# A change to a kernel

A Trainium2 kernel in Tile. Each change is traced through the code before it is run; then its result is given, and at the end why.

## The reference

~~~python
import jax, jax.numpy as jnp
from jax import lax
import numpy as np
D_MODEL = 1024
BATCH = 1
SEQ = 2048
DEPTH = 2
CHUNK = 64
PLE_DIM = 256
N_A = DEPTH // 2
N_B = DEPTH - N_A
POOL_WINDOWS = (2, 4, 8, 16)
N_POOL_GROUPS = len(POOL_WINDOWS)
POOL_GROUP_DIM = D_MODEL // N_POOL_GROUPS
POOL_WMAX = max(POOL_WINDOWS)
SB_HEADS = 16
SB_HEAD_DIM = D_MODEL // SB_HEADS
SB_SCALE = SB_HEAD_DIM ** -0.5
Q_BLOCK = 128
EPS = 1e-6
kernel_name = "yoco_pool_stickbreaking_hybrid"
def rms_norm(x, g):
    xf = x.astype(jnp.float32)
    y = xf * lax.rsqrt(jnp.mean(xf * xf, axis=-1, keepdims=True) + EPS)
    return (y * g.astype(jnp.float32)).astype(x.dtype)
def pool_mixer(h, w_in, w_group, scale, w_out):
    B, S, _ = h.shape
    u, z = jnp.split(h @ w_in, 2, axis=-1)
    u = u.reshape(B, S, N_POOL_GROUPS, POOL_GROUP_DIM)
    uf = u.astype(jnp.float32)
    cs = jnp.cumsum(uf, axis=1)
    cs_ext = jnp.pad(cs, ((0, 0), (POOL_WMAX, 0), (0, 0), (0, 0)))
    pos1 = jnp.arange(1, S + 1)
    means = []
    for g, w in enumerate(POOL_WINDOWS):
        lo = cs_ext[:, POOL_WMAX - w: POOL_WMAX - w + S, g]
        cnt = jnp.minimum(pos1, w).astype(jnp.float32)[None, :, None]
        means.append((cs[:, :, g] - lo) / cnt)
    pooled = (jnp.stack(means, axis=2) - uf).astype(h.dtype)
    mixed = jnp.einsum('bsgc,gcd->bsgd', pooled, w_group).reshape(B, S, D_MODEL) * scale
    return (mixed * jax.nn.silu(z)) @ w_out
def split_heads(t):
    B, S, _ = t.shape
    return t.reshape(B, S, SB_HEADS, SB_HEAD_DIM).transpose(0, 2, 1, 3)
def stick_breaking_attention(q, k, v):
    S = q.shape[2]
    outs = []
    for blk in range(S // Q_BLOCK):
        t0 = blk * Q_BLOCK
        L = t0 + Q_BLOCK
        logits = jnp.einsum('bhtd,bhsd->bhts', q[:, :, t0:L], k[:, :, :L]).astype(jnp.float32) * SB_SCALE
        t_idx = t0 + jnp.arange(Q_BLOCK)[:, None]
        s_idx = jnp.arange(L)[None, :]
        mask = s_idx < t_idx
        log_keep = jnp.where(mask, jax.nn.log_sigmoid(-logits), 0.0)
        later = lax.cumsum(log_keep, axis=log_keep.ndim - 1, reverse=True) - log_keep
        log_a = jax.nn.log_sigmoid(logits) + later
        a = jnp.where(mask, jnp.exp(log_a), 0.0)
        outs.append(jnp.einsum('bhts,bhsd->bhtd', a.astype(v.dtype), v[:, :, :L]))
    return jnp.concatenate(outs, axis=2)
def setup_inputs(seed: int = 0) -> dict:
    key = jax.random.key(seed)
    ks = jax.random.split(key, 20)
    D, C = D_MODEL, POOL_GROUP_DIM
    f32 = jnp.float32
    def nrm(k, shape, fan_in, gain=1.0):
        return jax.random.normal(k, shape, f32) * (gain * fan_in ** -0.5)
    def gain(k, shape):
        return 1.0 + 0.05 * jax.random.normal(k, shape, f32)
    return {
        "x": jax.random.normal(ks[0], (BATCH, SEQ, D), f32),
        "p": jax.random.normal(ks[1], (DEPTH, BATCH, SEQ, PLE_DIM), f32),
        "a_norm": gain(ks[2], (N_A, D)),
        "a_w_in": nrm(ks[3], (N_A, D, 2 * D), D),
        "a_w_group": nrm(ks[4], (N_A, N_POOL_GROUPS, C, C), C),
        "a_scale": gain(ks[5], (N_A, D)),
        "a_w_out": nrm(ks[6], (N_A, D, D), D, 0.5),
        "kv_norm": gain(ks[7], (D,)),
        "w_kv": nrm(ks[8], (D, 2 * D), D),
        "k_norm": gain(ks[9], (SB_HEAD_DIM,)),
        "b_norm": gain(ks[10], (N_B, D)),
        "b_w_in": nrm(ks[11], (N_B, D, 2 * D), D),
        "b_q_norm": gain(ks[12], (N_B, SB_HEAD_DIM)),
        "b_w_out": nrm(ks[13], (N_B, D, D), D, 0.5),
        "ple_w": nrm(ks[14], (DEPTH, PLE_DIM, D), PLE_DIM, 0.5),
        "ple_gate_w": nrm(ks[15], (DEPTH, D, D), D),
    }
def reference(x, p, a_norm, a_w_in, a_w_group, a_scale, a_w_out, kv_norm, w_kv, k_norm,
              b_norm, b_w_in, b_q_norm, b_w_out, ple_w, ple_gate_w):
    B, S, _ = x.shape
    k_sh = v_sh = None
    for i in range(DEPTH):
        if i < N_A:
            h = rms_norm(x, a_norm[i])
            x = x + pool_mixer(h, a_w_in[i], a_w_group[i], a_scale[i], a_w_out[i])
        else:
            j = i - N_A
            if j == 0:
                kv_in = rms_norm(x, kv_norm)
                k_all, v_all = jnp.split(kv_in @ w_kv, 2, axis=-1)
                k_sh = rms_norm(split_heads(k_all), k_norm)
                v_sh = split_heads(v_all)
            h = rms_norm(x, b_norm[j])
            q, z = jnp.split(h @ b_w_in[j], 2, axis=-1)
            q = rms_norm(split_heads(q), b_q_norm[j])
            o = stick_breaking_attention(q, k_sh, v_sh)
            o = o.transpose(0, 2, 1, 3).reshape(B, S, D_MODEL)
            x = x + (o * jax.nn.silu(z)) @ b_w_out[j]
        x = x + (p[i] @ ple_w[i]) * jax.nn.sigmoid(x @ ple_gate_w[i])
    return x
_drawn_inputs = setup_inputs
def setup_inputs(seed=0):
    import zlib
    import numpy as np
    out = dict(_drawn_inputs(seed))
    spreads = {}
    factors = {'a_norm': 3.169,
     'a_scale': 4.426,
     'kv_norm': 6.002,
     'k_norm': 8.0,
     'b_norm': 5.954,
     'b_q_norm': 8.0}
    for name, (base, spread) in spreads.items():
        noise = np.random.default_rng([zlib.crc32(name.encode()), seed]).standard_normal(out[name].shape)
        drawn = base * np.exp(spread * noise) if base else spread * noise
        out[name] = __import__('jax').numpy.asarray(drawn.astype(out[name].dtype))
    for name, factor in factors.items():
        out[name] = (out[name] * factor).astype(out[name].dtype)
    return out
~~~

## The kernel

This version passes the check below. Parts that the changes do not touch are left out, as marked.

~~~python
import itertools
from contextlib import ExitStack
import concourse.bass as bass
import concourse.tile as tile
from concourse import mybir
from concourse._compat import with_exitstack
from concourse.masks import make_identity
F32 = mybir.dt.float32
F32R = mybir.dt.float32r
AF = mybir.ActivationFunctionType
ALU = mybir.AluOpType
AX = mybir.AxisListType
P = 128
D = 1024
S = 2048
KT = D // P
NH = 16
HD = 64
PLE = 256
W5 = 512
NSUB = S // W5
EPS = 1e-6
WIN = (2, 4, 8, 16)
STEPS = 22
HALO = 16
def f(ap):
    return ap.bitcast(F32)
@with_exitstack
def trunk_kernel(ctx, tc, x, xt, pt0, wut, cols, heads, zin, grp, aout, agate, aple,
                 bq, kv, bz, bout, bgate, bple, outt):
    nc = tc.nc
    V, A, G, T = nc.vector, nc.scalar, nc.gpsimd, nc.tensor
    cp = ctx.enter_context(tc.tile_pool(name="cp", bufs=1))
    dram = ctx.enter_context(tc.tile_pool(name="dram", bufs=1, space=bass.MemoryType.DRAM))
    ident = cp.tile([P, P], F32, name="ident")
    make_identity(nc, ident)
    ones = cp.tile([P, 1], F32, name="ones")
    V.memset(ones, 1.0)
    neghalf = cp.tile([P, 8], F32, name="neghalf")
    V.memset(neghalf, -0.5)
    rcnt = cp.tile([P, 4, HALO], F32, name="rcnt")
# ... lines 42 to 45 left out
    g_a = cp.tile([P, KT], F32, name="g_a")
    gains = cp.tile([P, 3 * KT], F32, name="gains")
    g_s, g_b, g_kv = (gains[:, i * KT : (i + 1) * KT] for i in range(3))
    gqk = cp.tile([P, 1], F32, name="gqk")
    r2all = cp.tile([P, NSUB, 4], F32, name="r2all")
    r2s = [r2all[:, s, :] for s in range(NSUB)]
    x2d = [[dram.tile([P, W5], F32, name=f"x2d{s}_{o}") for o in range(KT)] for s in range(NSUB)]
    x2p = [[dram.tile([P, 2, W5], F32, name=f"x2p{s}_{o}") for o in range(KT)] for s in range(NSUB - 1)]
    zd = [[dram.tile([P, W5], F32, name=f"zd{s}_{o}") for o in range(KT)] for s in range(NSUB)]
    qd = [[dram.tile([P, 2, W5], F32, name=f"qd{s}_{m}") for m in range(NH // 2)] for s in range(NSUB)]
    kd = [[dram.tile([P, 2, W5], F32, name=f"kd{s}_{m}") for m in range(NH // 2)] for s in range(NSUB)]
    vd = [[dram.tile([8, P, 4, P], F32, name=f"vd{s}_{b}") for b in range(2)] for s in range(NSUB)]
    ve = [[dram.tile([4, W5], F32, name=f"ve{s}_{b}") for b in range(2)] for s in range(NSUB)]
    wod = [dram.tile([P, 2, 2, 4, P], F32, name=f"wod{o}") for o in range(KT)]
    wgd = [dram.tile([P, 2, 2, 4, P], F32, name=f"wgd{o}") for o in range(KT)]
    wzd = [dram.tile([P, 2, 2, 4, P], F32, name=f"wzd{o}") for o in range(KT)]
    wld = [dram.tile([P, 2, 2, P], F32, name=f"wld{o}") for o in range(KT)]
    def rsqrt_mean(out_ap, ss, n, pool, tag):
        w = ss.shape[-1]
        ms = pool.tile([P, w], F32, tag=tag + "ms", name="ms")
        G.tensor_scalar(out=ms, in0=ss, scalar1=1.0 / n, scalar2=EPS, op0=ALU.mult, op1=ALU.add)
        G.tensor_tensor(out=out_ap, in0=ms, in1=neghalf[:, 0:w], op=ALU.pow)
    state = {"w": 0, "first": True, "raw": 0, "u": 0, "d": 0, "pin": True, "mid": None}
    split_once = {}
    pend = []
    def queue(**io_):
        ins = nc.sync.dma_start(**io_)
        if state["pin"]:
            tc.keep_in_program_order(ins)
        return ins
    def stored_late():
        now, pend[:] = list(pend), []
        for fn in now:
            fn()
    class Weights:
        def __init__(self, src, kts, c0, n, gain=None, kept=None, stay=lambda ins: ins):
            self.src, self.c0, self.n, self.gain, self.kept, self.stay = src, c0, n, gain, kept, stay
            self.kk = min(W5 // n, kts)
            self.units, self.raws = [], {}
            self.k0s = list(range(0, kts, self.kk))
        def part(self, half):
            return self.k0s if len(self.k0s) <= 4 and not half else self.k0s[4 * half : 4 * half + 4]
        def reread(self):
            if (self.kept, self.c0, 0) in split_once and not self.units:
                for k0 in self.part(0):
                    state["u"] += 1
                    self.units.append(wp[state["u"] % 2].tile([P, 2, self.kk, self.n], F32R, tag="wpair", name="wpair"))
                    queue(out=f(self.units[-1]), in_=split_once[self.kept, self.c0, k0])
        def fetch(self, half=0):
            for k0 in self.part(half):
                if (self.kept, self.c0, k0) in split_once:
                    continue
                state["raw"] += 1
                if state["raw"] % 3:
                    raw = io.tile([P, self.kk, self.n], F32, tag="io", name="wraw")
                else:
                    raw = wraw.tile([P, self.kk, self.n], F32, tag="wraw", name="wraw")
                queue(out=raw, in_=self.src[self.c0 // self.n, k0 // self.kk])
                self.raws[k0] = raw
        def convert(self, half=0):
            kk, n, gain, kept, c0 = self.kk, self.n, self.gain, self.kept, self.c0
            self.reread()
            for k0 in self.part(half):
# ... lines 109 to 111 left out
                pr = wp[state["u"] % 2].tile([P, 2, kk, n], F32R, tag="wpair", name="wpair")
# ... lines 113 to 125 left out
                if kept is not None:
                    d = split_once[kept, c0, k0] = dram.tile([P, 2, kk, n], F32, name=f"{kept}_{c0}_{k0}")
                    pend.append(lambda d=d, pr=pr: queue(out=d, in_=f(pr)))
    def wst(units, kt, hl, c0, n=P):
        kk = units[0].shape[2]
        return units[kt // kk][:, hl, kt % kk, c0 : c0 + n]
    def product(pss_, units, acts, c0s, order=None, beside=(), begin=True, end=True):
        beside = iter(beside)
        order = order or range(len(acts))
        for kt in order:
# ... lines 136 to 148 left out
    io = ctx.enter_context(tc.tile_pool(name="io", bufs=10))
    act = ctx.enter_context(tc.tile_pool(name="act", bufs=18))
    wboth = ctx.enter_context(tc.tile_pool(name="wboth", bufs=6))
    psboth = ctx.enter_context(tc.tile_pool(name="psboth", bufs=2, space=bass.MemoryType.PSUM))
    def pair(nm):
        return act.tile([P, 2, W5], F32R, tag="act", name=nm)
    def load_q(c, h):
        qa = io.tile([P, W5], F32R, tag="io", name="qa")
        qb = io.tile([P, W5], F32R, tag="io", name="qb")
        rows = qd[c][h // 2][h % 2 * HD : (h % 2 + 1) * HD]
        for l in range(2):
            nc.sync.dma_start(out=f(qa)[l * HD : (l + 1) * HD], in_=rows[:, l])
            nc.sync.dma_start(out=f(qb)[(1 - l) * HD : (2 - l) * HD], in_=rows[:, l])
        return qa, qb
    def load_k(kc, h):
        kk = io.tile([P, W5], F32R, tag="io", name="kk")
        rows = kd[kc][h // 2][h % 2 * HD : (h % 2 + 1) * HD]
        for l in range(2):
            nc.sync.dma_start(out=f(kk)[l * HD : (l + 1) * HD], in_=rows[:, l])
        return kk
    def load_v(kc, h):
        vv = io.tile([P, 4, P], F32R, tag="io", name="vv")
        nc.sync.dma_start(out=f(vv), in_=vd[kc][h // 8][h % 8])
        return vv
    def stored(src):
        units = []
        for u in [src[:, 0], src[:, 1]] if len(src.shape) == 5 else [src]:
            pr = wboth.tile([P, 2, u.shape[2], P], F32R, tag="wpair", name="wpair")
            nc.sync.dma_start(out=f(pr), in_=u)
            units.append(pr)
        return units
    early = {"v": [], "s": []}
    with ExitStack() as st:
        wraw = st.enter_context(tc.tile_pool(name="wraw", bufs=3))
        wpair = st.enter_context(tc.tile_pool(name="wpair", bufs=6))
        wp = (wpair, wboth)
        t2 = st.enter_context(tc.tile_pool(name="t2", bufs=2))
        psd = st.enter_context(tc.tile_pool(name="psd", bufs=4, space=bass.MemoryType.PSUM))
        pst = st.enter_context(tc.tile_pool(name="pst", bufs=2, space=bass.MemoryType.PSUM))
        def dense():
            state["d"] += 1
            return (psd if state["d"] % 3 else psboth).tile([P, W5], F32, tag="psd", name="psd")
        def turned():
            return pst.tile([P, 4, P], F32, tag="pst", name="pst")
        def tmp(nm):
            return t2.tile([P, W5], F32, tag="tmp", name=nm, bufs=8)
        hp = st.enter_context(tc.tile_pool(name="hp", bufs=1))
        halo = [[hp.tile([P, HALO], F32, name=f"halo{o}_{i}") for i in range(2)] for o in range(KT)]
        for o in range(KT):
            V.memset(halo[o][0], 0.0)
        def bcast(r, nm, rb=None):
            ps = turned()
            for j in range(4):
                ins = T.transpose(ps[:, j, :], r[:, j : j + 1].to_broadcast([P, P]), ident)
                if j == 0:
                    tc.keep_in_program_order(ins)
            if rb is None:
                rb = t2.tile([P, W5], F32, tag="rb", name="rb" + nm, bufs=1)
            A.copy(out=rb, in_=ps.rearrange("q j t -> q (j t)"))
            return rb
        def split(pr, src, lo):
            A.copy(out=pr[:, 0], in_=src)
            lo.tensor_tensor(out=pr[:, 1], in0=src, in1=f(pr[:, 0]), op=ALU.subtract)
        lag = []
        late = []
        def settle():
            while late:
                late.pop(0)()
        chunk = [{"zs": {}, "m": {}, "fold": {}} for _ in range(NSUB)]
        def load_x(s, q):
            xs = chunk[s].setdefault("xs", [])
            for o in (2 * q, 2 * q + 1):
                xin = io.tile([P, W5], F32, tag="io", name="xin")
                where = dict(out=xin, in_=xt[o * P : (o + 1) * P, s * W5 : (s + 1) * W5])
                if s or o:
                    queue(**where)
                else:
                    tc.keep_in_program_order(nc.scalar.dma_start(**where))
                xs.append(xin)
        def load_tokens(s, q):
            xn = pair("xn") if s else t2.tile([P, 2, W5], F32R, tag="t4", name="xn", bufs=4)
            xn = f(xn).rearrange("q e n -> q (e n)")
            t0 = s * W5 + q * P
            queue(out=xn, in_=x[0, t0 : t0 + P, :])
            chunk[s].setdefault("xn", []).append(xn)
        def prep(s):
            stay = (lambda ins: ins) if s else tc.keep_in_program_order
            xs, col = chunk[s]["xs"], chunk[s].setdefault("x", [])
            parts = t2.tile([P, 4], F32, tag="parts", name="parts")
            def squares(q):
                xn = chunk[s]["xn"][q]
                stay(A.activation(out=xn, in_=xn, func=AF.Square, accum_out=parts[:, q : q + 1]))
            def norm():
                r = t2.tile([P, 4], F32, tag="rx", name="rx")
                rsqrt_mean(r, parts, D, t2, "x")
                chunk[s]["r"] = r
            def all_squares():
                for q in range(4):
                    squares(q)
                    if q == 3:
                        norm()
                    yield
            if not s:
                chunk[0]["squares"] = all_squares()
            for o in range(KT):
                low = (lambda: None) if s else first_weights(o)
                pr = pair("xp")
                stay(A.copy(out=pr[:, 0], in_=xs[o]))
# ... lines 257 to 265 left out
        def load_first(g):
            wz0["c0"] = D + g * 256
            tc.keep_in_program_order(nc.scalar.dma_start(out=g_a, in_=cols[:, 0:KT]))
            for q in range(4):
                raw = (wraw if q < 3 else io).tile([P, 2, 256], F32, tag="wraw" if q < 3 else "io", name="wraw")
                queue(out=raw, in_=zin[4 + g, q])
                wz0["raw"].append(raw)
                load_x(0, q)
                if not q:
                    wz0["gs"] = load_gains()
        def first_weights(o):
            q, j = o // 2, o % 2
            raw, ga = wz0["raw"][q], g_a[:, o : o + 1]
            if not j:
                state["u"] += 1
                wz0["pair"].append(wp[state["u"] % 2].tile([P, 2, 2, 256], F32R, tag="wpair", name="wpair"))
# ... lines 282 to 284 left out
            def low():
                tc.keep_in_program_order(
                    V.scalar_tensor_tensor(out=pr[:, 1, j], in0=raw[:, j], scalar=ga, in1=f(pr[:, 0, j]),
                                           op0=ALU.mult, op1=ALU.subtract))
            def store():
                d = split_once["wi", wz0["c0"], 2 * q] = dram.tile([P, 2, 2, 256], F32, name=f"wz0_{q}")
                queue(out=d, in_=f(pr))
            if j:
                late.append(store)
            return low
        def first_beside():
            raws, wg = chunk[0]["fold"].pop(3)
            lead, folded = prep(0), fold(3, raws, wg)
            next(lead)
            next(lead)
            def behind():
                for kt in range(KT):
                    next(lead, None)
                    if kt == 4:
                        maps[3].convert()
                        wg.extend(maps[3].units)
                    if kt > 2:
                        next(folded, None)
                    if kt == 7:
                        maps[2].convert()
                    yield
                yield from folded
            return behind()
        def load_fold(g):
            raws = []
            wg = []
            for ct in range(2):
                raw = f(pair("uraw")).rearrange("q e n -> q (e n)")
                c0 = g * 256 + ct * P
                queue(out=raw, in_=wut[c0 : c0 + P, :])
                raws.append(raw)
            if g < 3:
                maps[g] = Weights(grp[g], 2, 0, 256, stay=tc.keep_in_program_order)
                maps[g].fetch()
            return raws, wg
        def fold(g, raws, wg):
            units = chunk[0].setdefault("wu", {})[g] = []
            wts = []
            stay = tc.keep_in_program_order
            def across(i):
                wt = pair("wt")
                src = raws[i % 2][:, i // 2 * W5 : (i // 2 + 1) * W5]
                stay(A.copy(out=wt[:, 0], in_=src))
                stay(V.tensor_tensor(out=wt[:, 1], in0=src, in1=f(wt[:, 0]), op=ALU.subtract))
                wts.append(wt)
            def mapped(i):
# ... lines 336 to 345 left out
                pr = wp[state["u"] % 2].tile([P, 2, 2, 256], F32R, tag="wpair", name="wpair")
# ... lines 347 to 352 left out
                d = split_once["wi", g * 256, 2 * i] = dram.tile([P, 2, 2, 256], F32, name=f"wu_{g}_{i}")
                pend.append(lambda: queue(out=d, in_=f(pr)))
            for i in range(4):
                across(i)
# ... lines 357 to 362 left out
        def turning(g):
            chunk[0]["fold"][g] = folded = fold(g, *chunk[0]["fold"][g])
            for kt in range(KT):
                if kt == 2:
                    maps[g].convert()
                if 2 < kt < 7:
                    next(folded)
                yield
        def second_beside(g):
            folded = chunk[0]["fold"].pop(g)
            if g == 2:
                folded = fold(g, *folded)
            for kt in range(KT):
                if g == 2 or kt > 3:
                    next(folded, None)
                if g == 2:
                    next(chunk[0]["squares"], None)
                yield
        def run_z(s, g, wz):
            ck = chunk[s]
            beside = ()
            if not s and g == 3:
                beside = first_beside()
                wz = wz0["pair"]
            elif not s and g:
                beside = turning(g - 1)
            pss2 = [dense(), dense()]
            product(pss2, wz, ck["x"], (0, P), range(KT), beside)
            settle()
            if not s and g == 3:
                ck["z3"] = pss2
                return
            if "rb" not in ck:
                ck["rb"] = bcast(ck["r"], "x")
            gate_of(ck, g, pss2)
        def gate_of(ck, g, pss2):
            zs = []
            for k in range(2):
                zr, sg = tmp("zr"), tmp("sg")
                V.tensor_tensor(out=zr, in0=pss2[k], in1=ck["rb"], op=ALU.mult)
                A.activation(out=sg, in_=zr, func=AF.Sigmoid)
                G.tensor_tensor(out=zr, in0=zr, in1=sg, op=ALU.mult)
                zs.append(zr)
            ck["zs"][g] = zs
        def run_u(s, g, wu):
            ck, win = chunk[s], WIN[g]
            pss2 = [dense(), dense()]
            product(pss2, wu or ck["wu"].pop(g), ck["x"], (0, P), None, second_beside(g - 1) if g and not s else ())
            if "z3" in ck:
                ck["rb"] = bcast(ck["r"], "x")
                gate_of(ck, g, ck.pop("z3"))
            for k in range(2):
                o = 2 * g + k
                ub = t2.tile([P, HALO + W5], F32, tag="ub", name="ub", bufs=2)
# ... lines 417 to 420 left out
                while sh < win:
                    nx = t2.tile([P, HALO + W5], F32, tag="us", name="us", bufs=2)
# ... lines 423 to 429 left out
                if s == 0:
                    t0 = t2.tile([P, HALO], F32, tag="t0", name="t0", bufs=1)
# ... lines 432 to 438 left out
                else:
                    split(pr, po, V)
        def whole(prs, nm):
            ts = []
            for pr in prs:
                ts.append(tmp(nm))
                G.tensor_tensor(out=ts[-1], in0=f(pr[:, 0]), in1=f(pr[:, 1]), op=ALU.add)
            return ts
        def run_o(s, b, wo):
            ck = chunk[s]
            ts = whole(ck["x"][2 * b : 2 * b + 2], "ta")
            pss2 = [dense(), dense()]
            if b < 2:
                product(pss2, wo, ck["m"], (0, P), [6, 7, 4, 5, 2, 3], end=False)
                if not b:
                    ck["o"] = pss2, wo, ts
                    return
                for (pss2, wo, ts), b in ((ck.pop("o"), 0), ((pss2, wo, ts), 1)):
                    product(pss2, wo, ck["m"], (0, P), [0, 1], begin=False)
                    residual(s, ts, pss2)
# ... lines 459 to 461 left out
        def residual(s, ts, pss2):
            ck = chunk[s]
            for t, ps in zip(ts, pss2):
                V.tensor_tensor(out=t, in0=ps, in1=t, op=ALU.add)
            for t in ts:
                pr = pair("x1")
                split(pr, t, V)
                ck.setdefault("x1", []).append(pr)
        def load_p(s):
            col = []
            for k in range(2):
                pin = io.tile([P, W5], F32, tag="io", name="pin")
                queue(out=pin, in_=pt0[0, k * P : (k + 1) * P, s * W5 : (s + 1) * W5])
                pr = pair("ple")
                split(pr, pin, V)
                col.append(pr)
            chunk[s]["p"] = col
        def run_g(s, b, wg, wl):
            ck = chunk[s]
            if b == 0:
                load_p(s)
            ts = whole(ck["x1"][2 * b : 2 * b + 2], "tx2")
            pss2, pls = [dense(), dense()], [dense(), dense()]
            product(pss2, wg, ck["x1"], (0, P))
# ... lines 486 to 492 left out
            for k in range(2):
                o, t = 2 * b + k, ts[k]
                pend.append(lambda s=s, o=o, t=t: queue(out=x2d[s][o], in_=t))
                pr = pair("x2")
                split(pr, t, V)
                ck.setdefault("x2", []).append(pr)
            for k in range(2):
                o, t = 2 * b + k, ts[k]
                sq = tmp("sq")
                A.activation(out=sq, in_=t, func=AF.Square)
                if o:
                    na = t2.tile([P, W5], F32, tag="acc", name="acc")
                    G.tensor_tensor(out=na, in0=ck["acc"], in1=sq, op=ALU.add)
                    sq = na
                ck["acc"] = sq
        def scaled(s, n):
            ck = chunk[s]
            if n == 0:
                ck["rb2"] = bcast(ck["r2"], "2")
            for o, t in ck.pop("whole", ()):
                V.tensor_tensor(out=t, in0=t, in1=ck["rb2"], op=ALU.mult)
                pr = t2.tile([P, 2, W5], F32R, tag="t4", name="xz", bufs=4)
                split(pr, t, V)
                pend.append(lambda o=o, pr=pr: queue(out=x2p[s][o], in_=f(pr)))
            for o in range(2 * n, min(2 * n + 2, KT)):
                t = t2.tile([P, HALO + W5], F32, tag="us", name="xw", bufs=2)[:, 0:W5]
                queue(out=t, in_=x2d[s][o])
                ck.setdefault("whole", []).append((o, t))
        def run_kvq(s, kind, b, ws):
            ck = chunk[s]
            for j0 in (0, 2):
                if j0 and state["mid"]:
                    state.pop("mid")()
                    state["mid"] = None
                pss2 = [dense(), dense()]
                for kt in range(KT):
                    for i in range(2):
                        tk = slice((j0 + i) * P, (j0 + i + 1) * P)
                        for xh, wh in ((0, 0), (1, 0), (0, 1)):
                            T.matmul(pss2[i], ck["x2"][kt][:, xh, tk], wst(ws, kt, wh, 0, W5),
                                     start=(kt == 0 and xh == 0 and wh == 0), stop=(kt == KT - 1 and wh == 1))
                    if kt == 2:
                        stored_late()
                    while j0 == 0 and kt == KT - 1 and lag:
                        lag.pop(0)()
                    if kind != "q" and kt == 4 and s + 1 < NSUB:
                        next(ck["nxt"], None)
                if "r2" not in ck:
                    ps = turned()
                    for j in range(4):
                        T.matmul(ps[:, 0, j : j + 1], ck["acc"][:, j * P : (j + 1) * P], ones,
                                 start=True, stop=True)
                    ss = t2.tile([P, 4], F32, tag="ssx", name="ss2")
                    A.copy(out=ss, in_=ps[:, 0, 0:4])
                    rsqrt_mean(r2s[s], ss, D, t2, "x")
                    ck["r2"] = r2s[s]
                fins = [token_major(s, kind, b, j0 + i, pss2[i]) for i in range(2)]
                if kind == "v":
                    settle()
                    (early["v"] if s == NSUB - 1 and b else late).extend(fins)
                else:
                    for fin in fins:
                        fin()
                if s + 1 < NSUB:
                    n = 4 * "qkv".index(kind) + 2 * b + j0 // 2 - 1
                    if 0 <= n <= KT // 2:
                        scaled(s, n)
                quarter = {("q", 1): 0, ("k", 0): 1, ("k", 1): 2, ("v", 0): 3}.get((kind, b))
                if quarter is not None and j0 == 0 and s + 1 < NSUB:
                    load_x(s + 1, quarter)
                    load_tokens(s + 1, quarter)
                    if "nxt" not in ck:
                        ck["nxt"] = prep(s + 1)
            if kind == "v" and b == 1 and s + 1 < NSUB:
                for _ in ck["nxt"]:
                    pass
        def token_major(s, kind, b, j, ps):
            tk = slice(j * P, (j + 1) * P)
            rj = chunk[s]["r2"][:, j : j + 1]
            ps8 = ps.rearrange("q (h d) -> q h d", d=HD)
            if kind == "v":
# ... lines 574 to 576 left out
                else:
                    vr = t2.tile([P, 8, HD], F32, tag="tmp", name="vr", bufs=8)
                    vs = t2.tile([P, 8, HD], F32, tag="qn", name="vs", bufs=5)
                A.activation(out=vr, in_=ps8, func=AF.Identity, scale=rj)
                last = s == NSUB - 1 and b
                start = nc.sync.dma_start if last else nc.scalar.dma_start
                prev, chunk[s]["vr"] = chunk[s].get("vr"), vr
                start(out=ve[s][b][j : j + 1], in_=vr.rearrange("q h d -> q (h d)")[P - 1 : P])
                def shifted(stay=lambda ins: ins):
                    for lo, hi in ((0, 112), (112, P - 1)):
                        stay(start(out=vs[lo + 1 : hi + 1], in_=vr[lo:hi]))
                    if j:
                        stay(start(out=vs[0:1], in_=prev[P - 1 : P]))
                    elif s:
                        stay(start(out=vs[0:1].rearrange("q h d -> q (h d)"), in_=ve[s - 1][b][3:4]))
                    else:
                        V.memset(vs[0:1], 0.0)
# ... lines 594 to 597 left out
                return lambda: differences(s, b, j, vr, vs)
            return keyed(s, kind, b, j, ps8, rj)
        def differences(s, b, j, vr, vs):
            if s == NSUB - 1 and b:
                stay = tc.keep_in_program_order
                vv = pair("vv").rearrange("q e (g n) -> q (e g) n", n=2 * HD).rearrange("q h (e d) -> q h e d", d=HD)
            else:
                stay = lambda ins: ins
                vv = t2.tile([P, 8, 2, HD], F32R, tag="t4", name="vv", bufs=4)
            stay(G.tensor_tensor(out=vs, in0=vs, in1=vr, op=ALU.subtract))
            stay(A.copy(out=vv[:, :, 0, :], in_=vs))
            stay(V.tensor_tensor(out=vv[:, :, 1, :], in0=vs, in1=f(vv[:, :, 0, :]), op=ALU.subtract))
            stay(queue(
                out=vd[s][b][:, :, j, :].rearrange("h q n -> q h n"), in_=f(vv).rearrange("q h e d -> q h (e d)")))
        def keyed(s, kind, b, j, ps8, rj):
            qs = t2.tile([P, 8, HD], F32, tag="tmp", name="qs", bufs=8)
            A.activation(out=qs, in_=ps8, func=AF.Identity, scale=rj)
            sq = t2.tile([P, 8, HD], F32, tag="tmp", name="sqq", bufs=8)
            A.activation(out=sq, in_=qs, func=AF.Square)
            ss = t2.tile([P, 8], F32, tag="ssq", name="ssq")
            V.tensor_reduce(out=ss, in_=sq, op=ALU.add, axis=AX.X)
            rq = t2.tile([P, 8], F32, tag="rq", name="rq")
            rsqrt_mean(rq, ss, HD, t2, "q")
            return lambda: normed(s, kind, b, j, qs, rq)
        def normed(s, kind, b, j, qs, rq):
            qn = t2.tile([P, 8, HD], F32, tag="qn", name="qn", bufs=5)
            tc.keep_in_program_order(
                V.tensor_tensor(out=qn, in0=qs, in1=rq.unsqueeze(2).to_broadcast([P, 8, HD]), op=ALU.mult))
            rows = chunk[s].setdefault((kind, b), [])
            rows.append(qn)
            if j < 3:
                return
            def finish(m):
# ... lines 631 to 636 left out
                hl = t2.tile([P, 2, W5], F32R, tag="t4", name="hl", bufs=4)
                if kind == "k":
                    split(hl, pt, V)
                else:
                    A.activation(out=hl[:, 0], in_=pt, func=AF.Identity, scale=gqk)
                    V.scalar_tensor_tensor(out=hl[:, 1], in0=pt, scalar=gqk, in1=f(hl[:, 0]),
                                           op0=ALU.mult, op1=ALU.subtract)
                queue(out=(kd if kind == "k" else qd)[s][4 * b + m], in_=f(hl))
            for m in range(4):
                lag.append(lambda m=m: finish(m))
        def load_gains():
            nc.scalar.dma_start(out=gains, in_=cols[:, KT:])
            gs = t2.tile([P, 2], F32, tag="gs", name="gs", bufs=1)
            nc.scalar.dma_start(out=gs, in_=heads)
            return gs
        def join_gains(gs):
            V.scalar_tensor_tensor(out=gqk, in0=gs[:, 1:2], scalar=HD ** -0.5, in1=gs[:, 0:1],
                                   op0=ALU.mult, op1=ALU.mult)
        steps = []
        for s in range(NSUB):
            for g in (3, 2, 1, 0):
                def load(g=g, s=s, z=0):
                    if not s and not z:
                        return (None,)
                    return (Weights(zin, KT, z * D + g * 256, 256, g_a, "wi"),)
                steps.append((lambda load=load: load(z=1), lambda *w, s=s, g=g: run_z(s, g, *w)))
# ... lines 663 to 666 left out
            for b in range(4):
                steps.append((lambda b=b: (Weights(agate, KT, b * 256, 256),
                                           Weights(aple, 2, b * 256, 256)),
                              lambda *w, s=s, b=b: run_g(s, b, *w)))
            for kind, wsrc, base, gain in (("q", bq, 0, g_b), ("k", kv, 0, g_kv), ("v", kv, D, g_kv)):
                for b in range(2):
                    def load(wsrc=wsrc, base=base, b=b, gain=gain, s=s, kind=kind):
                        return (Weights(wsrc, KT, base + b * W5, W5, gain),)
                    steps.append((load, lambda *w, s=s, kind=kind, b=b: run_kvq(s, kind, b, *w)))
        def keep(src, kts, k0, o, dst, gain=None):
            raw = io.tile([P, kts, P], F32, tag="io", name="kraw")
            queue(out=raw, in_=src[o, k0 // kts])
            def parted():
                pr = t2.tile([P, 2, kts, P], F32R, tag="t4", name="kpair", bufs=4)
                if gain is None:
                    split(pr, raw, G)
                else:
                    for j in range(kts):
                        g = gain[:, k0 + j : k0 + j + 1]
                        A.activation(out=pr[:, 0, j], in_=raw[:, j], func=AF.Identity, scale=g)
                        V.scalar_tensor_tensor(out=pr[:, 1, j], in0=raw[:, j], scalar=g, in1=f(pr[:, 0, j]),
                                               op0=ALU.mult, op1=ALU.subtract)
                pend.append(lambda: queue(out=dst, in_=f(pr)))
            waiting.append(parted)
        waiting = []
# ... lines 692 to 704 left out
        warm = t2.tile([P, 1], F32, tag="warm", name="warm", bufs=1)
# ... lines 706 to 710 left out
        def feed(i, act_, half=0):
            for w in fed[i] if i < len(steps) else ():
                if w and w.part(half):
                    getattr(w, act_)(half)
        for i, (_, run) in enumerate(steps):
# ... lines 716 to 723 left out
            if wide:
                feed(i + 1, "fetch", 1)
                def mid(i=i):
                    feed(i + 1, "convert", 1)
                    feed(i + 2, "fetch")
                state["mid"] = mid
            elif not i:
                feed(2, "fetch")
                for q in range(4):
# ... lines 733 to 746 left out
            if (8 if s else 10) <= step < (20 if s + 1 < NSUB else 16):
                kept.pop(0)()
                if s + 1 < NSUB and 12 <= step < (16 if s else 18):
                    kept.pop(0)()
            run(*[w and w.units for w in fed[i]])
        assert not kept
        settle()
        stored_late()
        state["pin"] = False
    with ExitStack() as st:
        kap = st.enter_context(tc.tile_pool(name="kap", bufs=1))
        ppool = st.enter_context(tc.tile_pool(name="ppool", bufs=12))
        t2 = st.enter_context(tc.tile_pool(name="s2", bufs=2))
        psa = st.enter_context(tc.tile_pool(name="psa", bufs=2, space=bass.MemoryType.PSUM))
        pso = st.enter_context(tc.tile_pool(name="pso", bufs=2, space=bass.MemoryType.PSUM))
        psl = st.enter_context(tc.tile_pool(name="psl", bufs=2, space=bass.MemoryType.PSUM))
        NK = 4
        kaps = [kap.tile([P, W5], F32, name=f"kap{i}") for i in range(NK)]
        zeros = kap.tile([P, 1], F32, name="zeros")
        V.memset(zeros, 0.0)
        ahead = kap.tile([P, W5], F32, name="ahead")
# ... lines 768 to 772 left out
        def soon(k, fn):
            if tail[0]:
                fn()
                return lambda: None
            item = (now[0] + k, len(due), fn)
            due.append(item)
            def force():
                if item in due:
                    due.remove(item)
                    fn()
            return force
        def settle(n=None):
            while due and (n is None or min(due, key=lambda d: d[0])[0] <= n):
                item = min(due, key=lambda d: d[0])
                due.remove(item)
                item[2]()
        def stay(ins):
            return ins if tail[0] else tc.keep_in_program_order(ins)
        def load_ends(c):
            raw = t2.tile([8, W5], F32, tag="tmp", name="ends", bufs=4)
            for b in range(2):
                nc.sync.dma_start(out=raw[4 * b : 4 * b + 4], in_=ve[c][b])
            def turned():
                pt = psa.tile([P, 4, 8], F32, tag="psa", name="psae")
                for m in range(4):
                    T.transpose(pt[:, m, :], raw[:, m * P : (m + 1) * P], ident[0:8, 0:8])
                en = t2.tile([P, NH // 2, 4], F32, tag="en", name="en")
                A.copy(out=en.rearrange("q (b m) j -> q m b j", b=2), in_=pt.rearrange("q m (b j) -> q m b j", b=2))
                ends[c] = en
            return turned
        def front(st, j):
            w = (j + 1) * P if st["diag"] else W5
            r0 = W5 - w
            ps = psl.tile([P, W5], F32, tag="psl", name="psl")
# ... lines 807 to 813 left out
            def scan():
                pp = ppool.tile([P, W5], F32, tag="pp", name="pp")
                if st["diag"]:
                    V.tensor_tensor_scan(out=pp[:, r0:][:, ::-1], data0=kp[:, r0:][:, ::-1],
                                         data1=ahead[:, r0:][:, ::-1], initial=1.0, op0=ALU.mult, op1=ALU.max)
                else:
                    V.tensor_tensor_scan(out=pp[:, ::-1], data0=kp[:, ::-1], data1=zeros.to_broadcast([P, W5]),
                                         initial=st["carry"][j], op0=ALU.mult, op1=ALU.add)
                st["carry"][j] = pp[:, r0 : r0 + 1]
                st["a"].append((pp, r0))
            return scan
        def turn(st, kt):
            j0 = kt if st["diag"] else 0
            pt = psa.tile([P, W5], F32, tag="psa", name="psa")
            for j in range(j0, 4):
                pp, r0 = st["a"][j]
                T.transpose(pt[:, j * P : (j + 1) * P], pp[:, r0 + kt * P : r0 + (kt + 1) * P], ident)
            at = t2.tile([P, 2, W5], F32R, tag="at", name="at", bufs=3)
            cs = slice(j0 * P, W5)
            A.copy(out=at[:, 0, cs], in_=pt[:, cs])
            V.tensor_tensor(out=at[:, 1, cs], in0=pt[:, cs], in1=f(at[:, 0, cs]), op=ALU.subtract)
            st["at"][kt] = at
        def gather(st, kt):
            cs = slice((kt if st["diag"] else 0) * P, W5)
            if st["diag"] and kt == 0:
                st["o"].append(pso.tile([P, W5], F32, tag="pso", name="pso"))
            po, at, vv = st["o"][0], st["at"].pop(kt), st["v"]
            T.matmul(po[:, cs], vv[:, kt, :], at[:, 0, cs], start=(st["diag"] and kt == 0), stop=False)
            T.matmul(po[:, cs], vv[:, kt, :], at[:, 1, cs], start=False, stop=(st["last"] and kt == 3))
            if st["last"] and kt == 3:
                half, os, ob, c, h2 = st["h"] % 2, st["os"], st["ob"], st["c"], st["h"] // 2
                mine, other = slice(half * HD, (half + 1) * HD), slice((1 - half) * HD, (2 - half) * HD)
                def gated():
                    zt = t2.tile([P, W5], F32, tag="zt", name="zt", bufs=1)
                    nc.sync.dma_start(out=zt, in_=zd[c][h2])
                    for j in range(4):
                        js = slice(j * P, (j + 1) * P)
                        stay(A.activation(out=os[:, js], in_=os[:, js], func=AF.Identity,
                                          bias=ends[c][:, h2, j : j + 1]))
                    G.tensor_tensor(out=os, in0=os, in1=zt, op=ALU.mult)
# ... lines 854 to 859 left out
        def dense():
            if tail[0] and tail[0] % 4:
                tail[0] += 1
                return psl.tile([P, W5], F32, tag="psl", name="psdt")
            if tail[0]:
                tail[0] += 1
            return psboth.tile([P, W5], F32, tag="psd", name="psd")
        def piecewise(ps, units, acts, c0):
            n = len(acts)
            for kt in range(n):
                T.matmul(ps, wst(units, kt, 0, c0), acts[kt][:, 0], start=(kt == 0), stop=False)
                yield
                T.matmul(ps, wst(units, kt, 0, c0), acts[kt][:, 1], start=False, stop=False)
                yield
                T.matmul(ps, wst(units, kt, 1, c0), acts[kt][:, 0], start=False, stop=(kt == n - 1))
                yield
        def pair_up(c):
            if len(ogs[c]) < len(outs[c]):
                os = outs[c][len(ogs[c])]
                pr = pair("og")
                stay(A.copy(out=pr[:, 0], in_=os))
                soon(1, lambda: (V if tail[0] else G).tensor_tensor(
                    out=pr[:, 1], in0=os, in1=f(pr[:, 0]), op=ALU.subtract))
                ogs[c].append(pr)
        def gate_z(c):
# ... lines 885 to 889 left out
            if c == NSUB - 1:
                ps = (psl if "w" in early else psa).tile([P, 4, P], F32, tag="psl" if "w" in early else "psa", name="psar")
                for j in range(4):
                    T.transpose(ps[:, j, :], r2s[c][:, j : j + 1].to_broadcast([P, P]), ident)
                rb = kap.tile([P, W5], F32, tag="rb", name="rb")
                A.copy(out=rb, in_=ps.rearrange("q j t -> q (j t)"))
            for o in range(KT):
# ... lines 897 to 899 left out
                zr = t2.tile([P, W5], F32, tag="tmp", name="zr", bufs=4)
                if c == NSUB - 1:
                    V.tensor_tensor(out=zr, in0=ps, in1=rb, op=ALU.mult)
                def silu(o=o, zr=zr, ps=ps):
                    sg = t2.tile([P, W5], F32, tag="tmp", name="sgz", bufs=4)
                    if c < NSUB - 1:
                        stay(A.copy(out=zr, in_=ps))
                        stay(A.activation(out=sg, in_=ps, func=AF.Sigmoid))
                    else:
                        stay(A.activation(out=sg, in_=zr, func=AF.Sigmoid))
                    G.tensor_tensor(out=zr, in0=zr, in1=sg, op=ALU.mult)
                    nc.sync.dma_start(out=zd[c][o], in_=zr)
# ... lines 912 to 914 left out
        POSTZ = 8 * 24
        HELD = 3 * 24
        POST = 8 * 24 + 8 * 31 + 2
        def post(c):
            pin = t2.tile([P, 2, W5], F32, tag="pin", name="pin", bufs=1)
# ... lines 920 to 924 left out
            for o in range(KT):
                wo = stored(wod[o])
                xr = t2.tile([P, W5], F32, tag="tmp", name="xr", bufs=4)
# ... lines 928 to 932 left out
                def halves(pr=pr, xr=xr):
                    stay(A.copy(out=pr[:, 0], in_=xr))
                    G.tensor_tensor(out=pr[:, 1], in0=xr, in1=f(pr[:, 0]), op=ALU.subtract)
# ... lines 936 to 938 left out
            for k in range(2):
                pr = t2.tile([P, 2, W5], F32R, tag="ple", name="ple")
# ... lines 941 to 946 left out
            for o in range(KT):
# ... lines 948 to 951 left out
                sg = t2.tile([P, W5], F32, tag="tmp", name="sg", bufs=4)
# ... lines 953 to 959 left out
                def finish(o=o, sg=sg, summed=summed):
                    summed()
                    nc.sync.dma_start(out=outt[o * P : (o + 1) * P, c * W5 : (c + 1) * W5], in_=sg)
# ... lines 963 to 971 left out
        def beside(c):
            if c == NSUB - 1:
                for cz in range(c, 0, -1):
                    yield from gate_z(cz)
                for _ in range(POSTZ - HELD):
                    next(last_z)
                    yield
                return
            if c == NSUB - 2:
                yield from last_z
            yield from post(c + 1)
        def widths(n, lag):
            i, j = divmod(n - lag, 4)
            if not 0 <= i < len(slots):
                return 0
            c, _, kc = slots[i]
            return (4 if kc < c else (j + 1 if not lag else 4 - j)) * P
        def shares(n0, n1, total):
            scan, turned_, gathered = ([widths(n, lag) for n in range(n0, n1)] for lag in (0, LAG_T, LAG_G))
            vector = [(0.15 + 0.0022 * a if a else 0.0) + (0.14 + 0.00105 * t if t else 0.0) for a, t in zip(scan, turned_)]
            tensor = [2 * max(0.109, 0.2265 * a / W5) * (a > 0) + 0.109 * t / P + 2 * max(0.109, 0.2265 * g / W5) * (g > 0)
                      for a, t, g in zip(scan, turned_, gathered)]
            part = lambda k: [max(0.5, (k * v - t) / 0.2265) + (AHEAD if n0 + i < LAG_T else 0)
                              for i, (v, t) in enumerate(zip(vector, tensor))]
            lo, hi = 0.0, 20.0
            for _ in range(60):
                mid = (lo + hi) / 2
                lo, hi = (mid, hi) if sum(part(mid)) < total else (lo, mid)
            return dict(zip(range(n0, n1), part(hi)))
# ... lines 1001 to 1008 left out
        LAG_T, LAG_G = 6, 8
        AHEAD = 4
# ... lines 1011 to 1016 left out
        def begin(i):
            c, h, kc = slots[i]
            if kc == c:
                if h == 1:
                    early["ends"] = load_ends(c)
                os = head["os"] if h % 2 else t2.tile([P, W5], F32, tag="os", name="os", bufs=9)
                ob = head["ob"] if h % 2 else t2.tile([P, W5], F32, tag="ob", name="ob", bufs=1)
                head.clear()
                head.update(q=early.pop("q", None) or load_q(c, h), carry=[None] * 4, o=[], os=os, ob=ob)
            kk = early["k"].pop(0) if early["k"] else load_k(kc, h)
            active[i] = dict(head, c=c, h=h, k=kk, v=load_v(kc, h), diag=kc == c, last=kc == 0, a=[], at={})
# ... lines 1028 to 1074 left out
def kernel(**inputs):
# ... lines 1076 to 1080 left out
    def columns(v):
        return _np.asarray(v).reshape(-1, P).T
    def packed(w, n, k):
        w = _np.asarray(w)
        kk = w.shape[0] // P // k
        return w.reshape(kk, k, P, -1, n).transpose(3, 0, 2, 1, 4)
    given = {n: _np.asarray(v) for n, v in inputs.items()}
    laid = {
# ... lines 1089 to 1094 left out
        "heads": _np.stack([_np.tile(given["k_norm"], 2), _np.tile(given["b_q_norm"][0], 2)], axis=1),
# ... lines 1096 to 1109 left out
    for name, v in laid.items():
        a = _np.ascontiguousarray(v)
        arrays[f"in_{name}_dram"] = a
        args.append(nc.dram_tensor(f"in_{name}_dram", a.shape, _mybir.dt.from_np(a.dtype), kind="ExternalInput").ap())
    args.append(nc.dram_tensor("out_0_dram", (D, S), F32, kind="ExternalOutput").ap())
# ... lines 1115 to 1119 left out
~~~

## The check

Each version is built for the chip and then run in the instruction-level simulator with its race detector on. The run must end, and the outputs must be finite and agree with the reference within bounds. A version can fail by a data race, a semaphore race, a deadlock, NaN or inf, wrong values, a read of memory that it has not written, or a refusal by the build. The simulator fills memory that was never written with NaN and refuses most reads of bytes that still belong to an earlier tile. Tile gives a tile its slot at its first write; tiles of one tag take their slots in the order in which the code first writes them, while other ready work may be reordered; a deadlock over slots is found when the kernel is built. The race detector takes semaphore waits and drains, with what follows from them, as order. Queue order serves between TensorE's matmuls and transposes, except in the row-tile case below; on another engine it does not order a compute instruction's write after an earlier compute instruction's read, whatever the distance. It also counts as data races, when nothing orders them, two engines on one PSUM bank and 32-partition quadrant, reads included; two matmuls from different row tiles of one tiling mode into one bank and quadrant; and two Pool instructions in which different Q7 cores both read or both write the same 16 partitions, the cores being counted from each operand's start partition. A wait on an engine's compute instruction covers its earlier compute instructions. Most reads of SBUF or PSUM bytes last written under another tensor's name are refused, padding included.

## Change 1, to the kernel above

~~~diff
--- before.py
+++ after.py
@@ -507,17 +507,18 @@
                 ck["acc"] = sq
         def scaled(s, n):
             ck = chunk[s]
-            if n == 0:
-                ck["rb2"] = bcast(ck["r2"], "2")
-            for o, t in ck.pop("whole", ()):
+            if n < 0:
+                ck["rb2"], ck["whole"] = bcast(ck["r2"], "2"), []
+            else:
+                o, t = ck["whole"].pop(0)
                 V.tensor_tensor(out=t, in0=t, in1=ck["rb2"], op=ALU.mult)
                 pr = t2.tile([P, 2, W5], F32R, tag="t4", name="xz", bufs=4)
                 split(pr, t, V)
-                pend.append(lambda o=o, pr=pr: queue(out=x2p[s][o], in_=f(pr)))
-            for o in range(2 * n, min(2 * n + 2, KT)):
+                pend.append(lambda: queue(out=x2p[s][o], in_=f(pr)))
+            for o in (0, 1) if n < 0 else range(n + 2, min(n + 3, KT)):
                 t = t2.tile([P, HALO + W5], F32, tag="us", name="xw", bufs=2)[:, 0:W5]
                 queue(out=t, in_=x2d[s][o])
-                ck.setdefault("whole", []).append((o, t))
+                ck["whole"].append((o, t))
         def run_kvq(s, kind, b, ws):
             ck = chunk[s]
             for j0 in (0, 2):
@@ -533,6 +534,11 @@
                                      start=(kt == 0 and xh == 0 and wh == 0), stop=(kt == KT - 1 and wh == 1))
                     if kt == 2:
                         stored_late()
+                    turn = {(0, 3): 0, (2, 1): 1, (2, 4): 2}.get((j0, kt))
+                    if turn is not None and s + 1 < NSUB and kind != "v":
+                        n = 3 * (2 * "qk".index(kind) + b - 1) + turn
+                        if -1 <= n < KT:
+                            scaled(s, n)
                     while j0 == 0 and kt == KT - 1 and lag:
                         lag.pop(0)()
                     if kind != "q" and kt == 4 and s + 1 < NSUB:
@@ -553,10 +559,6 @@
                 else:
                     for fin in fins:
                         fin()
-                if s + 1 < NSUB:
-                    n = 4 * "qkv".index(kind) + 2 * b + j0 // 2 - 1
-                    if 0 <= n <= KT // 2:
-                        scaled(s, n)
                 quarter = {("q", 1): 0, ("k", 0): 1, ("k", 1): 2, ("v", 0): 3}.get((kind, b))
                 if quarter is not None and j0 == 0 and s + 1 < NSUB:
                     load_x(s + 1, quarter)
~~~

### Trace

1. The diff, in its order.
- Hunk 1a: `scaled` starts at n = -1 rather than 0. That call makes `rb2` through a PSUM `pst` tile and empties `ck["whole"]`.
- Hunk 1b: each call with n >= 0 pops one piece, scales it on Vector and splits it into a `t4` tile `xz`.
- Hunk 1c: the deferred store changes from `lambda o=o, pr=pr:` to `lambda:`. It touches DRAM `x2p[s][o]`.
- Hunk 1d: the load loop takes pieces 0 and 1 at n = -1, then piece n + 2. It touches tag `us` (2 slots) and DRAM `x2d`.
- Hunk 2: `scaled` is called inside the kt loop of `run_kvq`, at (j0, kt) = (0,3), (2,1), (2,4), for q and k only.
- Hunk 3: the old call after the `fins` is removed.

2. The index n = 3 * (2 * kind + b - 1) + turn, by hand.
- q, b=0: -3, -2, -1. Only turn 2 (j0=2, kt=4) passes `-1 <= n < KT`, with n = -1.
- q, b=1: 0, 1, 2.
- k, b=0: 3, 4, 5.
- k, b=1: 6, 7, 8, of which 8 is dropped.
So n runs -1, 0, ..., 7 once each and in order. The guard `kind != "v"` is evaluated before `"qk".index(kind)`, so v raises nothing.

3. Is `ck["r2"]` present at n = -1? It is made after the kt loop of q, b=0, j0=0 by `ck["r2"] = r2s[s]`. The call with n = -1 falls in the j0=2 pass. The writer comes first.

4. Does `whole` hold the right piece at each pop?
- n=-1: the list becomes [0, 1].
- n=0: pops 0, loads 2, giving [1, 2].
- n=3: pops 3, loads 5, giving [4, 5].
- n=5: pops 5, loads 7, giving [6, 7].
- n=6: pops 6, `range(8, 8)` is empty.
- n=7: pops 7, list empty.
Each popped t belongs to piece n, so the pops are right.

5. Are the `x2d` bytes written before the loads? `run_g` appends their stores to `pend`. The `stored_late()` at kt=2 of q, b=0, j0=0 issues the last of them. The first load is issued in the j0=2 pass, and Tile's tracking of the DRAM tile puts the completion wait on it. No read precedes its write here.

6. The `us` tag has two slots. At n=0 the tile for piece 2 needs the slot of piece 0, whose last readers are the multiply and the split just above it. Those readers wait on no later load, and the pinned queue holds nothing ahead of them that needs the new tile. No cycle over `us` follows.

7. The `t4` tag has four slots. The piece from (0,3) waits in `pend` until kt=2 of the j0=2 pass, while at kt=7 of j0=0 the `lag` items write four `hl` tiles. Can these block one another? Slots come from a free pool, so one held `xz` leaves three, and each `hl` is released by its own immediate `queue`. The fourth `hl` can take the slot of an earlier one. The `kpair` tiles also use this tag, and the place where `waiting` is emptied is left out, so a deadlock here cannot be shown or excluded completely from the print.

8. New neighbours in the PSUM: `bcast` takes one `pst` tile in the middle of an open accumulation group in `pss2`, which sits in `psd` or `psboth`. Two live tiles never share a bank. The Trainium skill's PSUM page states that a first matmul clears written bits over its own 2 KiB bank only, so the open groups keep their bits.

9. The store closure. The lines of one call with n >= 0, in order:
`o, t = ck["whole"].pop(0)`
`pend.append(lambda: queue(out=x2p[s][o], in_=f(pr)))`
`for o in (0, 1) if n < 0 else range(n + 2, min(n + 3, KT)):`
The lambda has no defaults. Which values does it see when it runs? It reads the variables `s`, `o` and `pr` of that call of `scaled` at the time of `stored_late()`. Each call has its own variables, so `pr` and `s` are still right. But `o` is rebound by the `for` in the same function, before the call returns and so before any `stored_late()`.

10. The destinations by hand:
- n=0: piece 0 is stored to `x2p[s][2]`.
- n=1: piece 1 to `x2p[s][3]`.
- n=2: piece 2 to `x2p[s][4]`.
- n=3: piece 3 to `x2p[s][5]`.
- n=4: piece 4 to `x2p[s][6]`.
- n=5: piece 5 to `x2p[s][7]`.
- n=6: the range is empty, o stays 6, piece 6 to `x2p[s][6]`.
- n=7: piece 7 to `x2p[s][7]`.
So `x2p[s][0]` and `x2p[s][1]` get no write for any s in 0..2. `x2p[s][2]` to `x2p[s][5]` hold other pieces, and `x2p[s][6]` and `[7]` are written twice.

11. Does any other printed line write `x2p[s][0]`? The name appears at the `dram.tile` creation and in this store alone. The reading lines are left out; they can only lie in the attention phase, where `gate_z` forms z for chunks below the last from the scaled activations (`stay(A.copy(out=zr, in_=ps))` uses no `rb` when `c < NSUB - 1`, so its inputs are already scaled). A product over eight k tiles needs all eight pieces, 0 and 1 included.

12. What meets the fault first? A DRAM tile whose first write never comes is read as an activation. That is a read of never-written memory. Had it been let through, its NaN would run through the matmul into `zd` and the output. The misplaced pieces would give finite wrong values only if the unwritten two did not exist.

13. Weighing. The late binding of `o` is certain on every schedule. The `t4` pressure of step 7 is only a possibility. Steps 2 to 6 and 8 closed. The expected first failure is the read of `x2p[s][0]` or `x2p[s][1]`, never written; NaN in the output is the nearest alternative label.

Verdict before the run: it reads memory that it has not written, or goes out of bounds (chance of passing: 3 in 100).

### Result

The version produced NaN or inf.

~~~text
NonfiniteError: x2p2_0_152 has 131072 nan elements, 100%
~~~

## Trying a fix

Steps 9 to 11 found this: the stores' lambda sees the rebound `o`, so `x2p[2][0]` is never written. The message's `x2p2_0_152` is that tile, and its 131072 NaN elements are 128 * 2 * 512, all of it. Binding `o` and `pr` at the append cures every destination.

~~~diff
--- before.py
+++ after.py
@@ -515,5 +515,5 @@
                 pr = t2.tile([P, 2, W5], F32R, tag="t4", name="xz", bufs=4)
                 split(pr, t, V)
-                pend.append(lambda: queue(out=x2p[s][o], in_=f(pr)))
+                pend.append(lambda o=o, pr=pr: queue(out=x2p[s][o], in_=f(pr)))
             for o in (0, 1) if n < 0 else range(n + 2, min(n + 3, KT)):
                 t = t2.tile([P, HALO + W5], F32, tag="us", name="xw", bufs=2)[:, 0:W5]
~~~

The default values are taken before the load loop rebinds `o`, so pieces 0 to 7 each reach their own `x2p` tile once, for s in 0 to 2. No tile or instruction is added. What remains is the new placing: slots of `t4` beside `hl` and the `kpair` tiles, and the `us` pair. The build already passed with the same slot use and reached the NaN report, so a deadlock there is unlikely; a race that the NaN hid is the small remaining risk. Chance of passing: 93 in 100.

The patched version passed the check.

The patched version passed, so binding `o` at the append cures the fault; it was not run on a chip. The whole diff of change 1 stays otherwise, so nothing of its new placing is given up. The default `pr=pr` is not needed, since `pr` is not rebound within a call. The pass is of all hunks together and proves none of them alone. The printed lines show no other place to mend.

## Why change 1 failed

The deciding rule comes from the code (Python closures): a lambda without defaults reads the enclosing call's variable when it runs, not when it is made. Before the change, `lambda o=o, pr=pr:` fixed both values at the append, so the later load loop could rebind `o` harmlessly. A chip would be harmed too, by the code: it would read whatever DRAM held in the unwritten tiles and use pieces 0 to 3 in the wrong places. Not run.

The trace in hindsight. The cause was reached; the form was not exactly as forecast. Steps 9 and 10 decided it, and their destinations recount correctly.

Step 13 ranks the two labels the wrong way round: it expects first "the read of `x2p[s][0]` or `x2p[s][1]`, never written" and calls NaN in the output the nearest alternative. The message reports NaN itself, and in an intermediate DRAM tensor rather than an output.

Steps 11 and 12 rested on left-out reading lines; the message bears out that the tile was never filled. Step 7 left a deadlock over `t4` open: the patched version has the same `t4` use and passes, so that doubt closes. Its pass also agrees with steps 2 to 6 and 8.

To carry over. When a deferred lambda uses a name that no default argument fixes, check whether that name is rebound between the making of the lambda and its run, here by a `for o` loop after the append. If it is, list what each call then sees.
